# A change to a kernel

A Trainium2 kernel in Tile for eight cores. Each change is traced through the code before it is run; then its result is given, and at the end why.

## The inputs

From the reference program:

~~~python
D_MODEL = 1024
BATCH = 1
SEQ = 512
DEPTH = 1
CHUNK = 64
N_META = 16
HEAD_DIM = 64
D_MIX = D_MODEL
A_HEADS = 8
A_KV_HEADS = 2
A_GROUP = A_HEADS // A_KV_HEADS
WINDOW = 128
WINDOW_CHUNKS = WINDOW // CHUNK
B_HEADS = 8
SB_BLOCK = 128
D_FF = 2816
EPS = 1e-6
A_Q = A_HEADS * HEAD_DIM
A_KV = A_KV_HEADS * HEAD_DIM
B_W = B_HEADS * HEAD_DIM
D_IN = A_Q + 2 * A_KV + 3 * B_W
kernel_name = "hymba_swa_sink_stickbreaking_macaron"
_drawn_inputs = setup_float32
def setup_float32(seed: int = 0) -> dict:
    key = jax.random.key(0)
    ks = jax.random.split(key, 20)
    f32 = jnp.float32
    def w(k, shape, fan_in):
        return jax.random.normal(k, shape, f32) * (fan_in ** -0.5)
    def gain(k, shape):
        return 1.0 + 0.05 * jax.random.normal(k, shape, f32)
    return {
        "x": jax.random.normal(ks[0], (BATCH, SEQ, D_MODEL), f32),
        "meta_tokens": jax.random.normal(ks[1], (N_META, D_MODEL), f32),
        "ffn1_norm_g": gain(ks[2], (DEPTH, D_MODEL)),
        "ffn1_w_gate": w(ks[3], (DEPTH, D_MODEL, D_FF), D_MODEL),
        "ffn1_w_up": w(ks[4], (DEPTH, D_MODEL, D_FF), D_MODEL),
        "ffn1_w_down": w(ks[5], (DEPTH, D_FF, D_MODEL), D_FF),
        "mix_norm_g": gain(ks[6], (DEPTH, D_MODEL)),
        "w_in": w(ks[7], (DEPTH, D_MODEL, D_IN), D_MODEL),
        "q_norm_g": gain(ks[8], (DEPTH, HEAD_DIM)),
        "k_norm_g": gain(ks[9], (DEPTH, HEAD_DIM)),
        "sinks": 0.5 * jax.random.normal(ks[10], (DEPTH, A_HEADS), f32),
        "attn_out_g": gain(ks[11], (DEPTH, A_Q)),
        "sb_out_g": gain(ks[12], (DEPTH, B_W)),
        "w_o": w(ks[13], (DEPTH, D_MIX, D_MODEL), D_MIX),
        "ffn2_norm_g": gain(ks[14], (DEPTH, D_MODEL)),
        "ffn2_w_gate": w(ks[15], (DEPTH, D_MODEL, D_FF), D_MODEL),
        "ffn2_w_up": w(ks[16], (DEPTH, D_MODEL, D_FF), D_MODEL),
        "ffn2_w_down": w(ks[17], (DEPTH, D_FF, D_MODEL), D_FF),
    }
def setup_float32(seed=0):
    import zlib
    import numpy as np
    out = dict(_drawn_inputs(seed))
    spreads = {}
    factors = {'q_norm_g': 2.834, 'ffn2_norm_g': 3.951, 'sinks': 5.575}
    for name, (base, spread) in spreads.items():
        noise = np.random.default_rng([zlib.crc32(name.encode()), seed]).standard_normal(out[name].shape)
        drawn = base * np.exp(spread * noise) if base else spread * noise
        out[name] = __import__('jax').numpy.asarray(drawn.astype(out[name].dtype))
    for name, factor in factors.items():
        out[name] = (out[name] * factor).astype(out[name].dtype)
    return out
def setup_inputs():
    return {k: jnp.asarray(v).astype(jnp.bfloat16) for k, v in setup_float32(0).items()}
~~~

## The kernel

This version passes the check below. Parts that the changes do not touch are left out, as marked.

~~~python
import heapq
import ml_dtypes
import numpy as np
import concourse.bass as bass
from concourse import mybir
G = [list(range(8))]
BF = mybir.dt.bfloat16
F32 = mybir.dt.float32
AF = mybir.ActivationFunctionType
OP = mybir.AluOpType
ET = mybir.EngineType
AX = mybir.AxisListType
ALL = ("core_a", "core_b", "hbm")
EPS = 1e-6
NEG = -1e30
ZMAX = 40.0
def input_shard_spec():
    return {
        "ffn1_w_gate": (None, None, ALL),
        "ffn1_w_up": (None, None, ALL),
        "ffn1_w_down": (None, ALL, None),
        "ffn2_w_gate": (None, None, ALL),
        "ffn2_w_up": (None, None, ALL),
        "ffn2_w_down": (None, ALL, None),
        "w_o": (None, None, ALL),
        "mix_norm_g": (None, ALL),
        "sinks": (None, ALL),
    }
def _alibi_table():
    q = np.arange(128)[:, None]
    c = np.arange(128)[None, :]
    t = np.zeros((128, 320), np.float32)
    for j in range(4):
        t[:, 16 * j : 16 * j + 16] = 16 + 128 * j + q - np.arange(16)[None, :]
    t[:, 64:192] = np.where((q < 64) & (c >= 64), (q + 128) - c, 1e30)
    t[:, 192:320] = np.where((q >= 64) | (c < 64), np.abs(q - c), 1e30)
    return t
def kernel(tc, ins, outs):
    nc = tc.nc
    out = outs[0]
    NTOK = (272, 256)
    bf = ml_dtypes.bfloat16
    ident_np = np.eye(128, dtype=np.float32)
    ki, qi = np.arange(128)[:, None], np.arange(128)[None, :]
    cb = np.zeros((128, 642), np.float32)
    cb[:, 0:128] = np.where(ki >= qi, NEG, 0.0)
# ... lines 47 to 57 left out
    with (
        tc.sbuf_pool(name="sb", bufs=1) as sb,
        tc.sbuf_pool(name="wk", bufs=2) as wk,
        tc.psum_pool(name="ps", bufs=1) as ps,
    ):
        def S(shape, dt, name):
            return sb.tile(shape, dt, name=name)
        def MM(name="mm"):
            return ps.tile([128, 512], F32, name=name, tag="mm", bufs=5)
        def ST(name="st"):
            return ps.tile([128, 512], F32, name=name, tag="st", bufs=1)
        def TR(name="tr"):
            return ps.tile([128, 1024], BF, name=name, tag="tr", bufs=1)
        mm = nc.tensor.matmul
        x_sb = S([128, 4, 1024], BF, "x_sb")
        meta = S([16, 1024], BF, "meta")
        x = ins["x"][0].rearrange("(t p) d -> p t d", p=128)
        w1g, w1u = S([128, 8, 352], BF, "w1g"), S([128, 8, 352], BF, "w1u")
        w2g, w2u = S([128, 8, 352], BF, "w2g"), S([128, 8, 352], BF, "w2u")
        w1d, w2d = S([128, 3, 1024], BF, "w1d"), S([128, 3, 1024], BF, "w2d")
        w_in = S([128, 8, 6, 64], BF, "w_in")
        w_o = S([128, 8, 128], BF, "w_o")
        vec1 = S([8, 128], BF, "vec1")
        vec = S([64, 128], BF, "vec")
        I = S([128, 128], BF, "I")[:]
# ... lines 83 to 91 left out
        ss1 = [S([128, 8, 3 - h], F32, f"ss1_{h}") for h in range(2)]
        att = [S([128, 8, 256], BF, f"att{h}") for h in range(2)]
        ssa = [S([128, 8, 4], F32, f"ssa_{h}") for h in range(2)]
        h2a = [S([128, 8, 256], BF, f"h2a{h}") for h in range(2)]
        ss2 = [S([128, 8, 2], F32, f"ss2_{h}") for h in range(2)]
        rcd = [[S([128, 1024], BF, f"rcd{h}_{t}") for t in range(2)] for h in range(2)]
        fin = [[S([64, 8, 256], BF, f"fin{h}_{t}") for t in range(2)] for h in range(2)]
        h2z = [S([128, 8, 128], BF, f"h2z{h}") for h in range(2)]
        shared = [*recv, *hg, *ss1, *att, *ssa, *h2a, *ss2, *rcd[0], *rcd[1], *fin[0], *fin[1]]
        mhalf = S([128, 1], F32, "mhalf")
        eps_c = S([128, 1], F32, "eps_c")
# ... lines 103 to 106 left out
        gqk = S([128, 1], F32, "gqk")
        halfI = S([128, 128], BF, "halfI")
        xn = [S([128, 8, NTOK[h]], BF, f"xn{h}") for h in range(2)]
        act1 = [S([128, 3, NTOK[h]], BF, f"act1_{h}") for h in range(2)]
        h1T = [S([128, 256], F32, f"h1T{h}") for h in range(2)]
        qT = [S([128, 256], BF, f"qT{h}") for h in range(2)]
        kT = [S([128, NTOK[h]], BF, f"kT{h}") for h in range(2)]
        vm = S([16, 128], BF, "vm")
        vt = [S([128, 128], BF, f"vt{j}") for j in range(4)]
        act2 = [S([128, 3, 256], BF, f"act2_{h}") for h in range(2)]
        MT = [(0, 128), (128, 128), (256, 96)]
        with tc.collective(replica_groups=G, shared_outs=[t[:] for t in shared], sems=22) as cc:
            sem_i = iter(cc.sems)
            def send(dst, src, **kw):
                s = next(sem_i)
                if not isinstance(dst, bass.AP):
                    dst = dst[:]
                inc = cc.remote_dma_broadcast_einops(dst, src, remote_sem=s, **kw)
                cc.wait_inc(s, inc, acquire=[dst])
            def rs_act(dst, src, w, add=EPS):
                t = wk.tile([128, w], F32, name=f"lnr{w}")
                nc.scalar.activation(t[:], src, AF.Ln, bias=eps_c[:])
                nc.scalar.activation(dst, t[:], AF.Exp, scale=-0.5)
            def rs_pool(dst, src, w, add=EPS):
                t = wk.tile([128, w], F32, name=f"pw{w}")
                nc.vector.tensor_scalar(t[:], src, add, None, OP.add)
                nc.gpsimd.tensor_tensor(dst, t[:], mhalf[:].broadcast_to([128, w]), OP.pow)
            D = nc.sync.dma_start
            D(out=x_sb[:, 0, :], in_=x[:, 0, :])
# ... lines 136 to 142 left out
            def load_down(t, w):
                D(out=t[:, 0:2, :], in_=w[0:256, :].rearrange("(k p) f -> p k f", p=128))
                D(out=t[0:96, 2, :], in_=w[256:352, :])
            load_down(w1d, ins["ffn1_w_down"][0])
            pid = nc.sync.partition_id()
            pid_pool = nc.gpsimd.partition_id()
            D(out=cst[:], in_=d_cb[:])
            nc.vector.memset(vec[:], 1.0)
# ... lines 151 to 157 left out
            for i, o in enumerate(offs):
                D(out=w_in[:, :, i, :], in_=wi[:, :, bass.ds(o, 64)])
            D(out=slope[:], in_=d_slope[bass.ds(pid * 128, 128), :])
            D(out=sink[:], in_=ins["sinks"][:].broadcast_to([128, 1]))
            D(out=ali[:], in_=d_ali[:])
            def gate(t):
                nc.vector.memset(t, 0.0)
            def load_w2(part):
                if part == 0:
                    gate(w2g[0:1, 0:1, 0:1])
                    D(out=w2g[:], in_=ins["ffn2_w_gate"][0].rearrange("(k p) f -> p k f", p=128))
                elif part == 1:
                    gate(w2u[0:1, 0:1, 0:1])
                    D(out=w2u[:], in_=ins["ffn2_w_up"][0].rearrange("(k p) f -> p k f", p=128))
                elif part == 2:
                    gate(w_o[0:1, 0:1, 0:1])
                    gate(w_o[64:65, 0:1, 0:1])
                    wo = ins["w_o"][0]
                    D(out=w_o[0:64], in_=wo[0:512].rearrange("(r p) f -> p r f", p=64))
                    D(out=w_o[64:128], in_=wo[512:1024].rearrange("(r p) f -> p r f", p=64))
                else:
                    gate(w2d[0:1, 0:1, 0:1])
                    gate(w2d[0:1, 2:3, 0:1])
                    load_down(w2d, ins["ffn2_w_down"][0])
            dm = S([128, 512], BF, "dm")
            wps = ps.tile([128, 512], F32, name="wps")
            def warm(n, w=512):
                for _ in range(n):
                    mm(wps[:, 0:w], dm[:, 0:128], dm[:, 0:w], start=True, stop=True)
            diag = [S([128, 128], BF, f"diag{i}") for i in range(5)]
            r32 = S([128, 5], F32, "r32")
            def stat(i):
                src, n = (x_sb[:, i, :], 128) if i < 4 else (meta[:], 16)
                ss = wk.tile([128, 3], F32, name="ssx", bufs=3)
                ja = wk.tile([128, 512], BF, name="ja")
                jb = wk.tile([128, 1024], BF, name="jb")
                if i == 4:
                    nc.scalar.activation(jb[0:n], src, AF.Square, accum_out=ss[0:n, 0:1])
                    nc.vector.tensor_scalar(ss[0:n, 2:3], ss[0:n, 0:1], 1024 * EPS, None, OP.add)
                else:
                    nc.vector.tensor_tensor_reduce(ja[0:n], src[:, 0:512], src[:, 0:512], 1.0, 0.0, OP.mult, OP.add, ss[0:n, 0:1])
                    nc.scalar.activation(jb[0:n, 0:512], src[:, 512:1024], AF.Square, accum_out=ss[0:n, 1:2])
                    nc.vector.scalar_tensor_tensor(ss[0:n, 2:3], ss[0:n, 0:1], 1024 * EPS, ss[0:n, 1:2], OP.add, OP.add)
                nc.gpsimd.tensor_tensor(r32[0:n, i : i + 1], ss[0:n, 2:3], mhalf[0:n], OP.pow)
            def mkdiag(i):
                n = 128 if i < 4 else 16
                nc.vector.tensor_scalar(diag[i][0:n, 0:n], I[0:n, 0:n], r32[0:n, i : i + 1], 32.0, OP.mult, OP.mult)
            def xt(h, i, c0, plan):
                for k0, nk, dve in plan:
                    p = MM("xt")
                    for k in range(nk):
                        mm(p[:, 128 * k : 128 * k + 128], x_sb[:, i, 128 * (k0 + k) : 128 * (k0 + k + 1)], diag[i][:], start=True, stop=True)
                    if dve:
                        nc.vector.tensor_tensor(xn[h][:, k0 : k0 + nk, c0 : c0 + 128], p[:, 0 : 128 * nk].rearrange("p (k t) -> p k t", k=nk), gT1[:, k0 : k0 + nk].unsqueeze(2).broadcast_to([128, nk, 128]), OP.mult)
                    else:
                        for k in range(nk):
                            nc.scalar.activation(xn[h][:, k0 + k, c0 : c0 + 128], p[:, 128 * k : 128 * k + 128], AF.Copy, scale=gT1[:, k0 + k : k0 + k + 1])
            def xt_meta():
                p = MM("xtm")
                for k in range(8):
                    mm(p[:, 16 * k : 16 * k + 16], meta[:, 128 * k : 128 * k + 128], diag[4][0:16, 0:16], start=True, stop=True)
                nc.vector.tensor_tensor(xn[0][:, :, 0:16], p[:, 0:128].rearrange("p (k t) -> p k t", k=8), gT1[:].unsqueeze(2).broadcast_to([128, 8, 16]), OP.mult)
            def gu_tile(p, wt, xin, n, m):
                o, w = MT[m]
                for k in range(8):
                    mm(p[0:w, 0:n], wt[:, k, o : o + w], xin[:, k, :], start=(k == 0), stop=(k == 7))
            sgt = {}
            def ffn1_gu(h, kind, m):
                n, w = NTOK[h], MT[m][1]
                p = MM("gu")
                gu_tile(p, w1g if kind == "g" else w1u, xn[h], n, m)
                if kind == "g":
                    t = wk.tile([128, 272], BF, name="sg", bufs=4)
                    sgt[h, m] = t
                    nc.scalar.activation(t[0:w, 0:n], p[0:w, 0:n], AF.Silu)
                else:
                    nc.vector.tensor_tensor(act1[h][0:w, m, :], p[0:w, 0:n], sgt[h, m][0:w, 0:n], OP.mult)
            dd = {}
            def down1(h, f):
                n = NTOK[h]
                if f == 0:
                    dd[h] = sb.tile([128, 8, n], BF, name=f"d1_{h}", tag="big", bufs=2)
# ... lines 240 to 250 left out
            def reduce1(h):
                n = NTOK[h]
                p = MM("red")
                o = n - 256
                if h == 0:
                    mm(p[:, 0:16], meta_own[:], I[0:16, 0:16], start=True, stop=False)
                for t in range(2):
                    mm(p[:, o + 128 * t : o + 128 * t + 128], x_own[:, 2 * h + t, :], I, start=h == 1 and t == 0, stop=False)
                for r in range(8):
                    mm(p[:, 0:n], halfI[:], recv[h][:, r, :], start=False, stop=(r == 7))
                pj[h, "red"] = p
            def reduce_ev(h):
                n = NTOK[h]
                p = pj[h, "red"]
                pay = S([128, n], BF, f"pay1_{h}")
                sq = wk.tile([128, 272], BF, name="sq")
                pj[h, "sq"] = sq
                nc.scalar.activation(pay[:], p[:, 0:n], AF.Copy, scale=gT[:, 16:17])
                nc.scalar.activation(sq[:, 0:n], p[:, 0:n], AF.Square, scale=1 / 32)
                send(hg[h], pay[:], repeat="R p f -> S p R f")
            def reduce_keep(h):
                nc.vector.tensor_copy(h1T[h][:], pj[h, "red"][:, NTOK[h] - 256 : NTOK[h]])
            def col_sums(sq, c0s, rhs, w, name, dst):
                s = ST()
                for i, c0 in enumerate(c0s):
                    mm(s[:, w * i : w * i + w], sq[:, c0 : c0 + 128], rhs, start=True, stop=True)
                n = w * len(c0s)
                so = S([128, n], F32, name)
                nc.vector.tensor_copy(so[:], s[:, 0:n])
                send(dst, so[:], repeat="R p f -> S p R f")
            def reduce_ss(h):
                c0s = [c0 for _, c0, _ in proj_tiles(h)]
                col_sums(pj[h, "sq"], c0s, ones[:, 0:1], 1, f"so1_{h}", ss1[h])
            def sum_r(src, w):
                t = wk.tile([128, w], F32, name=f"sr{w}")
                nc.vector.tensor_reduce(t[:], src[:].rearrange("p r t -> p t r"), AX.X, OP.add)
                return t
            def proj_tiles(h):
                o = NTOK[h] - 256
                lst = [(2 * h + t, o + 128 * t, 128) for t in range(2)]
                return [(-1, 0, 16)] + lst if h == 0 else lst
            def proj_mm(h, i):
                j, c0, w = proj_tiles(h)[i]
                p = MM("pj")
                for k in range(8):
                    mm(p[0:w, 0:256], hg[h][:, k, c0 : c0 + w], w_in[:, k, 0:4, :], start=(k == 0), stop=(k == 7))
                pj[h, i] = p
            def proj_v(h, i):
                j, c0, w = proj_tiles(h)[i]
                if i == 0:
                    pj[h, "v"] = MM("pjv")
                p = pj[h, "v"]
                for k in range(8):
                    mm(p[0:w, 128 * i : 128 * i + 128], hg[h][:, k, c0 : c0 + w], w_in[:, k, 4:6, :], start=(k == 0), stop=(k == 7))
            def proj_vev(h, i):
                j, c0, w = proj_tiles(h)[i]
                dst = vm if j < 0 else vt[j]
                nc.scalar.activation(dst[:], pj[h, "v"][0:w, 128 * i : 128 * i + 128], AF.Copy, scale=pj[h, "y"][0:w, i, 1:2])
            def proj_r(h):
                nt = len(proj_tiles(h))
                ms = sum_r(ss1[h], nt)
                nc.vector.tensor_scalar(ms[:], ms[:], EPS, None, OP.add)
                pj[h, "s"] = ms
                v = wk.tile([128, 3, 4], F32, name="vn")
                nc.vector.memset(v[:], 1.0)
                nc.vector.tensor_copy(v[:, 0:nt].rearrange("p t (c a) -> p t c a", a=2)[:, :, :, 1], ms[:, 0:nt].unsqueeze(2).broadcast_to([128, nt, 2]))
                pj[h, "vn"] = v
                pj[h, "y"] = wk.tile([128, 3, 4], F32, name="yn")
            def proj_sq(h, i):
                j, c0, w = proj_tiles(h)[i]
                p = pj[h, i]
                junk = wk.tile([128, 64], BF, name="junkp")
                msq = wk.tile([128, 2], F32, name="msq", bufs=3)
                for c in range(2):
                    nc.scalar.activation(junk[0:w], p[0:w, 128 * c : 128 * c + 64], AF.Square, scale=0.125, accum_out=msq[0:w, c : c + 1])
                ms = pj[h, "s"][0:w, i : i + 1]
                v2 = pj[h, "vn"][0:w, i].rearrange("p (c a) -> p c a", a=2)
                nc.vector.scalar_tensor_tensor(v2[:, :, 0], ms.broadcast_to([w, 2]), EPS, msq[0:w], OP.mult, OP.add)
            def proj_pow(h, i0, n):
                v, y = pj[h, "vn"], pj[h, "y"]
                nc.scalar.activation(v[:, i0 : i0 + n], v[:, i0 : i0 + n], AF.Ln)
                nc.scalar.activation(y[:, i0 : i0 + n], v[:, i0 : i0 + n], AF.Exp, scale=-0.5)
            def proj_scale(h, i):
                j, c0, w = proj_tiles(h)[i]
                p, y = pj[h, i], pj[h, "y"]
                qk = wk.tile([128, 4, 64], BF, name="qk", bufs=3)
                nc.vector.tensor_tensor(qk[0:w], p[0:w, 0:256].rearrange("p (a b) -> p a b", b=64), y[0:w, i].unsqueeze(2).broadcast_to([w, 4, 64]), OP.mult)
                pj[h, "qk", i] = qk
            def proj_T(h, i):
                j, c0, w = proj_tiles(h)[i]
                if i == 0:
                    pj[h, "tr"] = TR("trq")
                    pj[h, "trk"] = ps.tile([128, 1024], BF, name="trk", tag="mm", bufs=5)
                tr, trk, qk = pj[h, "tr"], pj[h, "trk"], pj[h, "qk", i]
                o = NTOK[h] - 256
                qk2 = qk[:].rearrange("p a b -> p (a b)")
                if j >= 0:
                    nc.tensor.transpose(tr[:, c0 - o : c0 - o + 128], qk2[:, 0:128], I)
                nc.tensor.transpose(trk[:, c0 : c0 + w], qk2[0:w, 128:256], I[0:w, 0:w])
            def proj_ev(h):
                tr = pj[h, "tr"]
                nc.scalar.activation(kT[h][:], pj[h, "trk"][:, 0 : NTOK[h]], AF.Copy)
                nc.vector.tensor_scalar(qT[h][:], tr[:, 0:256], gqk[:], None, OP.mult)
            at = {}
            def key(h, b):
                if b < 0:
                    return kT[0][:, 0:16], 16, vm
                return (kT[0][:, 16 + 128 * b : 144 + 128 * b] if b < 2 else kT[1][:, 128 * (b - 2) : 128 * (b - 1)]), 128, vt[b]
            GRP = [[(1, 0), (0, 128)], [(-1, 0)]], [[(3, 0), (2, 128)], [(1, 0), (0, 256)], [(-1, 0)]]
            def gcol(h, b):
                return 128 if b == 2 * h + 1 else 0
            def b_z(h, g):
# ... lines 363 to 375 left out
                e = wk.tile([128, 512], F32, name=f"e{g}", bufs=1)
                nc.vector.tensor_scalar(e[0:n, 0:w], z[0:n, 0:w], ZMAX, None, OP.min)
                at[h, "e", g] = (e, n, w)
            def b_sp(h, g):
                e, n, w = at[h, "e", g]
                sp = wk.tile([128, 512], BF, name=f"sp{g}", bufs=1)
                nc.scalar.activation(e[0:n, 0:w], e[0:n, 0:w], AF.Exp)
                nc.scalar.activation(sp[0:n, 0:w], e[0:n, 0:w], AF.Ln, bias=1.0)
                for b, o in GRP[h][g]:
                    at[h, "sp", b] = (sp, o)
# ... lines 386 to 404 left out
            def b_dev(h, g):
                e, n, w = at[h, "e", g]
                s = at[h, "S", g]
                P = wk.tile([128, 512], F32, name="P", bufs=2)
                a = wk.tile([128, 512], BF, name=f"a{g}", bufs=1)
                nc.scalar.activation(P[0:n, 0:w], s[0:n, 0:w], AF.Exp, scale=-1.0)
                nc.vector.tensor_tensor(a[0:n, 0:w], e[0:n, 0:w], P[0:n, 0:w], OP.mult)
                for b, o in GRP[h][g]:
                    at[h, "a", b] = (a, o)
            def a_scores(h, jj):
                j = 2 * h + jj
                na = 144 if j == 0 else 272
                qa = qT[h][0:64, 128 * jj : 128 * jj + 128]
                k0, k1 = kT[0], kT[1]
                if j < 2:
                    amm = [(0, k0, 0, na)]
                elif j == 2:
                    amm = [(0, k0, 0, 16), (16, k0, 144, 128), (144, k1, 0, 128)]
                else:
                    amm = [(0, k0, 0, 16), (16, k1, 0, 256)]
                sa = MM("sa")
                for o, kt, c, w in amm:
                    mm(sa[:, o : o + w], qa, kt[0:64, c : c + w], start=True, stop=True)
                nm = wk.tile([128, 4], F32, name="nm", bufs=4)
                nc.vector.tensor_tensor_reduce(sc[j][:, 0:na], sa[:, 0:na], bias[:, j, 0:na], -1.0, sc[j][:, na : na + 1], OP.add, OP.min, nm[:, 0:1])
                at[h, "nm", jj] = nm
            def a_exp(h, jj):
                j = 2 * h + jj
                na = 144 if j == 0 else 272
                nm = at[h, "nm", jj]
                pa = wk.tile([128, 273], BF, name="pa", bufs=2)
                nc.scalar.activation(pa[:, 0 : na + 1], sc[j][:, 0 : na + 1], AF.Exp, scale=-1.0, bias=nm[:, 0:1], accum_out=nm[:, 1:2])
                at[h, "pa", jj] = pa
            def a_nrm(h, jj):
                j = 2 * h + jj
                na = 144 if j == 0 else 272
                nm, pa = at[h, "nm", jj], at[h, "pa", jj]
                nc.vector.reciprocal(nm[:, 2:3], nm[:, 1:2])
                nc.vector.tensor_scalar(pa[:, 0:na], pa[:, 0:na], nm[:, 2:3], None, OP.mult)
            def a_trans(h, jj):
                j = 2 * h + jj
                nb = 1 if j == 0 else 2
                pa = at[h, "pa", jj]
                if jj == 0:
                    at[h, "tr"] = TR("trp")
                tr = at[h, "tr"]
                b0 = 512 * jj
                for i in range(nb):
                    nc.tensor.transpose(tr[:, b0 + 128 * i : b0 + 128 * i + 128], pa[:, 16 + 128 * i : 144 + 128 * i], I)
                nc.tensor.transpose(tr[0:16, b0 + 256 : b0 + 384], pa[:, 0:16], I)
            def a_tev(h, jj):
                j = 2 * h + jj
                nb = 1 if j == 0 else 2
                tr = at[h, "tr"]
                b0 = 512 * jj
                tA = wk.tile([128, 384], BF, name="tA", bufs=2)
                nc.vector.tensor_copy(tA[:, 0 : 128 * nb], tr[:, b0 : b0 + 128 * nb])
                nc.vector.tensor_copy(tA[0:16, 256:384], tr[0:16, b0 + 256 : b0 + 384])
                at[h, "tA", jj] = tA
            def a_values(h, jj):
                if jj == 0:
                    at[h, "o"] = MM("oT")
                oT = at[h, "o"]
                j = 2 * h + jj
                nb = 1 if j == 0 else 2
                tA = at[h, "tA", jj]
                oc = slice(128 * jj, 128 * jj + 128)
                mm(oT[0:64, oc], vm[:, 0:64], tA[0:16, 256:384], start=True, stop=False)
                for i in range(nb):
                    mm(oT[0:64, oc], vt[j - nb + 1 + i][:, 0:64], tA[:, 128 * i : 128 * i + 128], start=False, stop=i == nb - 1)
            def b_values(h):
                oT = at[h, "o"]
                a, o = at[h, "a", -1]
                last = 2 * h + 1
                a0, o0 = at[h, "a", last - 1]
                mm(oT[64:128, 0:256], vt[last - 1][:, 64:128], a0[:, o0 : o0 + 256], start=True, stop=False)
                a1, o1 = at[h, "a", last]
                mm(oT[64:128, 128:256], vt[last][:, 64:128], a1[:, o1 : o1 + 128], start=False, stop=False)
                for b in range(last - 2, -1, -1):
                    a2, o2 = at[h, "a", b]
                    mm(oT[64:128, 0:256], vt[b][:, 64:128], a2[:, o2 : o2 + 256], start=False, stop=False)
                mm(oT[64:128, 0:256], vm[:, 64:128], a[0:16, o : o + 256], start=False, stop=True)
            def att_send(h):
                oT = at[h, "o"]
                pay = S([128, 256], BF, f"paya_{h}")
                sq = wk.tile([128, 272], BF, name="sq")
                nc.scalar.activation(pay[:], oT[:, 0:256], AF.Copy)
                nc.scalar.activation(sq[:, 0:256], oT[:, 0:256], AF.Square, scale=512**-0.5)
                send(att[h], pay[:], repeat="R p f -> S p R f")
                at[h, "sq"] = sq
            def att_ss(h):
                col_sums(at[h, "sq"], (0, 128), cst[:, 640:642], 2, f"soa_{h}", ssa[h])
            op = {}
            def out_mm(h):
                pA, pB = MM("pA"), MM("pB")
                for r in range(8):
                    mm(pA[:, 0:256], w_o[0:64, r, :], att[h][0:64, r, :], start=(r == 0), stop=(r == 7))
                    mm(pB[:, 0:256], w_o[64:128, r, :], att[h][64:128, r, :], start=(r == 0), stop=(r == 7))
                op[h, "p"] = pA, pB
            def out_ev(h):
                pA, pB = op[h, "p"]
                sA = wk.tile([128, 256], F32, name="sA", bufs=1)
                sB = wk.tile([128, 256], F32, name="sB", bufs=1)
                nc.vector.tensor_copy(sA[:], pA[:, 0:256])
                nc.scalar.activation(sB[:], pB[:, 0:256], AF.Copy)
                op[h, "s"] = sA, sB
            def out_r(h, rs):
                yb = wk.tile([128, 4], BF, name="yb")
                rs(yb[:], sum_r(ssa[h], 4)[:], 4)
                op[h, "yb"] = yb
            def out_rb(h):
                yb = op[h, "yb"]
                s = MM("rab")
                for c in range(2):
                    for t in range(2):
                        mm(s[:, 256 * c + 128 * t : 256 * c + 128 * t + 128], yb[:, 2 * t + c : 2 * t + c + 1].broadcast_to([128, 128]), I, start=True, stop=True)
                sA, sB = op[h, "s"]
                t1 = wk.tile([128, 256], F32, name="t1", bufs=1)
                t2 = wk.tile([128, 256], F32, name="t2", bufs=1)
                nc.vector.tensor_tensor(t1[:], sA[:], s[:, 0:256], OP.mult)
                nc.vector.tensor_tensor(t2[:], sB[:], s[:, 256:512], OP.mult)
                nc.vector.tensor_tensor(t1[:], t1[:], h1T[h][:], OP.add)
                pay = S([128, 256], BF, f"pay2_{h}")
                nc.vector.tensor_tensor(pay[:], t1[:], t2[:], OP.add)
                send(h2a[h], pay[:], repeat="R p f -> S p R f")
                op[h, "pay"] = pay
            def out_ss(h):
                sq = wk.tile([128, 272], BF, name="sq")
                nc.scalar.activation(sq[:, 0:256], op[h, "pay"][:], AF.Square, scale=1 / 32)
                op[h, "sq"] = sq
                col_sums(op[h, "sq"], (0, 128), ones[:, 0:1], 1, f"so2_{h}", ss2[h])
            f2 = {}
            def ffn2_mm(h, kind, m):
                p = MM("gu2")
                f2[h, kind, m] = p
                gu_tile(p, w2g if kind == "g" else w2u, h2a[h], 256, m)
            def ffn2_r(h, rs):
                yb = wk.tile([128, 2], BF, name="yb2")
                rs(yb[:], sum_r(ss2[h], 2)[:], 2)
                f2[h, "yb"] = yb
            def ffn2_rb(h):
                s = ST()
                for t in range(2):
                    mm(s[:, 128 * t : 128 * t + 128], f2[h, "yb"][:, t : t + 1].broadcast_to([128, 128]), I, start=True, stop=True)
                r2 = wk.tile([128, 256], BF, name="r2")
                nc.vector.tensor_copy(r2[:], s[:, 0:256])
                f2[h, "r2"] = r2
            def ffn2_g(h, m):
                w = MT[m][1]
                gr = wk.tile([128, 256], F32, name="gr", bufs=3)
                nc.vector.tensor_tensor(gr[0:w], f2[h, "g", m][0:w, 0:256], f2[h, "r2"][0:w], OP.mult)
                f2[h, "gr", m] = gr
            def ffn2_s(h, m):
                w = MT[m][1]
                t = wk.tile([128, 256], BF, name="sg2", bufs=3)
                f2[h, "sg", m] = t
                nc.scalar.activation(t[0:w], f2[h, "gr", m][0:w], AF.Silu)
                nc.vector.tensor_tensor(t[0:w], t[0:w], f2[h, "r2"][0:w], OP.mult)
            def ffn2_u(h, m):
                w = MT[m][1]
                sv = lambda ap: ap.rearrange("p (s t a) -> p s t a", t=2, a=16)
                nc.vector.tensor_tensor(
                    act2[h][0:w, m, :].rearrange("p (t s a) -> p s t a", t=2, a=16), sv(f2[h, "u", m][0:w, 0:256]), sv(f2[h, "sg", m][0:w]), OP.mult
                )
            def down2(h, t, c):
                if t == 0 and c == 0:
                    f2[h, "d"] = sb.tile([128, 2, 1024], BF, name=f"d2_{h}", tag="big", bufs=2)
                d = f2[h, "d"]
                if h == 1 and t == 1 and c == 1:
                    pp = MM("d2a"), MM("d2b")
                    for i, p in enumerate(pp):
                        for kk, (o, w) in enumerate(MT):
                            mm(p[:, 0:256], act2[h][0:w, kk, 128 * t : 128 * t + 128], w2d[0:w, kk, 512 + 256 * i : 768 + 256 * i], start=(kk == 0), stop=(kk == 2))
                    nc.vector.tensor_copy(d[:, t, 512:768], pp[0][:, 0:256])
                    nc.scalar.activation(d[:, t, 768:1024], pp[1][:, 0:256], AF.Copy)
                    send(rcd[h][t], d[:, t, :], rearrange="R (S a) f -> S (R a) f")
                    return
                p = MM("d2")
                for kk, (o, w) in enumerate(MT):
                    mm(p[:], act2[h][0:w, kk, 128 * t : 128 * t + 128], w2d[0:w, kk, 512 * c : 512 * c + 512], start=(kk == 0), stop=(kk == 2))
                if c:
                    nc.scalar.activation(d[:, t, 512 * c : 512 * c + 512], p[:], AF.Copy)
                    send(rcd[h][t], d[:, t, :], rearrange="R (S a) f -> S (R a) f")
                else:
                    nc.vector.tensor_copy(d[:, t, 512 * c : 512 * c + 512], p[:])
            def fin_own(h):
                mine = bass.ds(pid_pool * 32, 32)
                for q in range(4):
                    dst = h2z[h][:, 2 * q : 2 * q + 2, q::4].rearrange("p i (t a) -> p i t a", t=2)
                    nc.gpsimd.tensor_copy(dst, h2a[h][:, 2 * q : 2 * q + 2, mine].rearrange("p i (t a) -> p i t a", t=2))
            def fin_res(h):
                p = MM("res")
                for i in range(8):
                    mm(p[:, 128 * (i % 2) : 128 * (i % 2) + 128], h2z[h][:, i, :], I, start=i == 0, stop=i == 7)
                res = S([128, 256], F32, f"res{h}")
                nc.scalar.activation(res[:], p[:, 0:256], AF.Copy)
                f2[h, "res"] = res
                f2[h, "o"] = S([128, 256], BF, f"o{h}")
            def final(h, t):
                p = MM("fin")
                rows = slice(64 * t, 64 * t + 64)
                for q in range(4):
                    mm(p[rows, 0:256], cst[:, 384 + 64 * q : 448 + 64 * q], rcd[h][t][:, 256 * q : 256 * q + 256], start=q == 0, stop=q == 3, tile_position=(0, 64 * t))
                o = f2[h, "o"][rows]
                nc.vector.tensor_tensor(o, p[rows, 0:256], f2[h, "res"][rows], OP.add)
                send(fin[h][t], o, repeat="R p f -> S p R f")
                dst = out[0, 256 * h : 256 * h + 256, :].rearrange("(r u a) d -> u r (a d)", u=2, a=16)[t]
                nc.sync.dma_start(out=dst.rearrange("r (p c) -> p r c", c=256), in_=fin[h][t][:])
            def spread(t0, t1, fns):
                n = len(fns)
                for i, f in enumerate(fns):
                    yield t0 + (t1 - t0) * i / max(n, 1)
                    f()
            L = lambda f, *a: lambda: f(*a)
            GU0 = [("g", 0), ("g", 1), ("g", 2), ("u", 0), ("u", 1), ("u", 2)]
            GU = [("g", 0), ("u", 0), ("g", 1), ("u", 1), ("g", 2), ("u", 2)]
            rsA = rs_act
            def chain0():
# ... lines 623 to 631 left out
                mkdiag(0)
                pv = TR("pv")
                nc.tensor.transpose(pv[:, 0:8], vec1[:], I[0:8, 0:8])
                nc.vector.tensor_copy(gT1[:], pv[:, 0:8])
                mkdiag(1)
                stat(4)
                warm(2)
                xt(0, 0, 16, [(0, 4, True), (4, 4, False)])
                mkdiag(4)
                xt(0, 1, 144, [(0, 4, True)])
                xt_meta()
                xt(0, 1, 144, [(4, 2, True), (6, 2, False)])
                yield from spread(5.0, 10.8, [L(ffn1_gu, 0, *a) for a in GU0])
                yield from spread(13.7, 17.0, [L(down1, 0, f) for f in range(8)])
# ... lines 646 to 709 left out
                yield 40
                out_mm(0)
                yield 40.2
                out_r(0, rs_pool)
                out_ev(0)
                yield 42
                out_rb(0)
                yield 42.2
                out_ss(0)
                ffn2_r(0, rs_pool)
                yield 46
                ffn2_mm(0, "g", 0)
                ffn2_mm(0, "g", 1)
                yield 46.2
                ffn2_rb(0)
                ffn2_g(0, 0)
                ffn2_s(0, 0)
                yield 47
                ffn2_g(0, 1)
                ffn2_s(0, 1)
                ffn2_mm(0, "g", 2)
                yield 49.2
                ffn2_mm(0, "u", 0)
                ffn2_g(0, 2)
                ffn2_s(0, 2)
                ffn2_u(0, 0)
                ffn2_mm(0, "u", 1)
                ffn2_u(0, 1)
                yield 50.2
                ffn2_mm(0, "u", 2)
                ffn2_u(0, 2)
                fin_own(0)
                down2(0, 0, 0)
                down2(0, 0, 1)
                yield 52.1
                down2(0, 1, 0)
                down2(0, 1, 1)
                fin_res(0)
                yield 55.1
                final(0, 0)
                yield 56.1
                final(0, 1)
            def chain1():
                yield 5.5
                stat(2)
# ... lines 755 to 757 left out
                mkdiag(3)
                plan = [(0, 4, True), (4, 4, False)]
                yield 12.7
                xt(1, 2, 0, plan)
# ... lines 762 to 832 left out
                yield 46.5
                out_r(1, rs_pool)
                out_mm(1)
                yield 47.1
                out_ev(1)
                yield 49
                out_rb(1)
                yield 50.1
                out_ss(1)
                ffn2_r(1, rs_pool)
                yield 52
                ffn2_mm(1, "g", 0)
                ffn2_rb(1)
                ffn2_mm(1, "g", 1)
                ffn2_g(1, 0)
                ffn2_s(1, 0)
                ffn2_g(1, 1)
                ffn2_s(1, 1)
                yield 53
                ffn2_mm(1, "g", 2)
                ffn2_g(1, 2)
                ffn2_s(1, 2)
                ffn2_mm(1, "u", 0)
                ffn2_u(1, 0)
                yield 55.2
                ffn2_mm(1, "u", 1)
                ffn2_u(1, 1)
                yield 56
                fin_own(1)
                ffn2_mm(1, "u", 2)
                ffn2_u(1, 2)
                yield 66
                down2(1, 0, 0)
                down2(1, 0, 1)
                fin_res(1)
                down2(1, 1, 0)
                down2(1, 1, 1)
                warm(3)
                yield 69
                final(1, 0)
                warm(2)
                final(1, 1)
            def prep():
                yield 8.5
                for h in range(2):
                    nc.gpsimd.memset(h2z[h][:], 0.0)
                nc.gpsimd.tensor_copy(meta_own[:], meta[:, bass.ds(pid_pool * 128, 128)])
                nc.gpsimd.tensor_copy(x_own[:], x_sb[:, :, bass.ds(pid_pool * 128, 128)])
                yield 13.6
                nc.vector.tensor_scalar(halfI[:], I, 0.5, None, OP.mult)
                pv = TR("pv2")
                nc.tensor.transpose(pv[:, 0:64], vec[:], I[0:64, 0:64])
                nc.vector.tensor_copy(gT[:], pv[:, 0:64])
                nc.vector.scalar_tensor_tensor(gqk[:], gT[:, 17:18], 0.125, gT[:, 18:19], OP.mult, OP.mult)
                nc.vector.memset(gqk[64:128], 0.125)
                yield 18.5
                nc.vector.tensor_scalar(bias[:, :, 0:16], ali[:, 0:64].rearrange("p (j m) -> p j m", m=16), slope[:], None, OP.mult)
                nc.vector.tensor_scalar(bias[:, 0, 16:144], ali[:, 192:320], slope[:], None, OP.mult)
                for j in range(1, 4):
                    nc.vector.tensor_scalar(bias[:, j, 16:272], ali[:, 64:320], slope[:], None, OP.mult)
                for j in range(4):
                    na = 144 if j == 0 else 272
                    nc.vector.tensor_scalar(sc[j][:, na : na + 1], sink[:], -1.0, None, OP.mult)
                fold = lambda e, w, k: L(e.tensor_scalar, w[:, k, :], w[:, k, :], gT[:, 8 + k : 9 + k], None, OP.mult)
                yield from spread(22.0, 24.5, [fold(nc.vector, w2g, k) for k in range(8)])
                yield from spread(30.1, 31.2, [fold(nc.vector, w2u, k) for k in range(3, 8)])
                yield from spread(33, 36, [L(nc.gpsimd.tensor_scalar, w_o[:, k, :], w_o[:, k, :], gT[:, 32 + k : 33 + k], None, OP.mult) for k in range(8)])
                yield from spread(36, 37, [fold(nc.gpsimd, w2u, k) for k in range(3)])
            with tc.manual_schedule(engines={ET.PE, ET.Activation, ET.DVE, ET.Pool}):
                q = []
# ... lines 903 to 911 left out
~~~

## The check

Each version is built for the chip and then run in the instruction-level simulator with its race detector on. The run must end, and the outputs must be finite and agree with the reference within bounds. A version can fail by a data race, a semaphore race, a deadlock, NaN or inf, wrong values, a read of memory that it has not written, or a refusal by the build. The simulator fills memory that was never written with NaN and refuses most reads of bytes that still belong to an earlier tile. Tile gives a tile its slot at its first write; tiles of one tag take their slots in the order in which the code first writes them, while other ready work may be reordered; a deadlock over slots is found when the kernel is built.

## Change 1, to the kernel above

~~~diff
--- before.py
+++ after.py
@@ -113,7 +113,7 @@
         kT = [S([128, NTOK[h]], BF, f"kT{h}") for h in range(2)]
         vm = S([16, 128], BF, "vm")
         vt = [S([128, 128], BF, f"vt{j}") for j in range(4)]
-        act2 = [S([128, 3, 256], BF, f"act2_{h}") for h in range(2)]
+        act2 = [[S([128, 3, 128], BF, f"act2_{h}{t}") for t in range(2)] for h in range(2)]
         MT = [(0, 128), (128, 128), (256, 96)]
         with tc.collective(replica_groups=G, shared_outs=[t[:] for t in shared], sems=22) as cc:
             sem_i = iter(cc.sems)
@@ -497,35 +497,38 @@
             op = {}
             def out_mm(h):
                 pA, pB = MM("pA"), MM("pB")
-                for r in range(8):
-                    mm(pA[:, 0:256], w_o[0:64, r, :], att[h][0:64, r, :], start=(r == 0), stop=(r == 7))
-                    mm(pB[:, 0:256], w_o[64:128, r, :], att[h][64:128, r, :], start=(r == 0), stop=(r == 7))
+                for t in range(2):
+                    c = slice(128 * t, 128 * t + 128)
+                    for r in range(8):
+                        mm(pA[:, c], att[h][0:64, r, c], w_o[0:64, r, :], start=(r == 0), stop=(r == 7))
+                        mm(pB[:, c], att[h][64:128, r, c], w_o[64:128, r, :], start=(r == 0), stop=(r == 7))
                 op[h, "p"] = pA, pB
             def out_ev(h):
                 pA, pB = op[h, "p"]
-                sA = wk.tile([128, 256], F32, name="sA", bufs=1)
-                sB = wk.tile([128, 256], F32, name="sB", bufs=1)
+                sA = wk.tile([128, 256], BF, name="sA", bufs=1)
+                sB = wk.tile([128, 256], BF, name="sB", bufs=1)
                 nc.vector.tensor_copy(sA[:], pA[:, 0:256])
                 nc.scalar.activation(sB[:], pB[:, 0:256], AF.Copy)
                 op[h, "s"] = sA, sB
             def out_r(h, rs):
-                yb = wk.tile([128, 4], BF, name="yb")
-                rs(yb[:], sum_r(ssa[h], 4)[:], 4)
-                op[h, "yb"] = yb
+                y = wk.tile([128, 4], F32, name="yo")
+                rs(y[:], sum_r(ssa[h], 4)[:], 4)
+                dg = wk.tile([128, 4, 128], BF, name="dg", bufs=1)
+                for i in range(4):
+                    if i % 2:
+                        nc.scalar.activation(dg[:, i, :], I, AF.Copy, scale=y[:, i : i + 1])
+                    else:
+                        nc.vector.tensor_scalar(dg[:, i, :], I, y[:, i : i + 1], None, OP.mult)
+                op[h, "dg"] = dg
             def out_rb(h):
-                yb = op[h, "yb"]
+                dg, (sA, sB) = op[h, "dg"], op[h, "s"]
                 s = MM("rab")
-                for c in range(2):
-                    for t in range(2):
-                        mm(s[:, 256 * c + 128 * t : 256 * c + 128 * t + 128], yb[:, 2 * t + c : 2 * t + c + 1].broadcast_to([128, 128]), I, start=True, stop=True)
-                sA, sB = op[h, "s"]
-                t1 = wk.tile([128, 256], F32, name="t1", bufs=1)
-                t2 = wk.tile([128, 256], F32, name="t2", bufs=1)
-                nc.vector.tensor_tensor(t1[:], sA[:], s[:, 0:256], OP.mult)
-                nc.vector.tensor_tensor(t2[:], sB[:], s[:, 256:512], OP.mult)
-                nc.vector.tensor_tensor(t1[:], t1[:], h1T[h][:], OP.add)
+                for t in range(2):
+                    c = slice(128 * t, 128 * t + 128)
+                    mm(s[:, c], sA[:, c], dg[:, 2 * t, :], start=True, stop=False)
+                    mm(s[:, c], sB[:, c], dg[:, 2 * t + 1, :], start=False, stop=True)
                 pay = S([128, 256], BF, f"pay2_{h}")
-                nc.vector.tensor_tensor(pay[:], t1[:], t2[:], OP.add)
+                nc.vector.tensor_tensor(pay[:], s[:, 0:256], h1T[h][:], OP.add)
                 send(h2a[h], pay[:], repeat="R p f -> S p R f")
                 op[h, "pay"] = pay
             def out_ss(h):
@@ -534,64 +537,63 @@
                 op[h, "sq"] = sq
                 col_sums(op[h, "sq"], (0, 128), ones[:, 0:1], 1, f"so2_{h}", ss2[h])
             f2 = {}
-            def ffn2_mm(h, kind, m):
+            def f_mm(h, kind, t):
                 p = MM("gu2")
-                f2[h, kind, m] = p
-                gu_tile(p, w2g if kind == "g" else w2u, h2a[h], 256, m)
-            def ffn2_r(h, rs):
-                yb = wk.tile([128, 2], BF, name="yb2")
-                rs(yb[:], sum_r(ss2[h], 2)[:], 2)
-                f2[h, "yb"] = yb
-            def ffn2_rb(h):
-                s = ST()
-                for t in range(2):
-                    mm(s[:, 128 * t : 128 * t + 128], f2[h, "yb"][:, t : t + 1].broadcast_to([128, 128]), I, start=True, stop=True)
-                r2 = wk.tile([128, 256], BF, name="r2")
-                nc.vector.tensor_copy(r2[:], s[:, 0:256])
-                f2[h, "r2"] = r2
-            def ffn2_g(h, m):
-                w = MT[m][1]
-                gr = wk.tile([128, 256], F32, name="gr", bufs=3)
-                nc.vector.tensor_tensor(gr[0:w], f2[h, "g", m][0:w, 0:256], f2[h, "r2"][0:w], OP.mult)
-                f2[h, "gr", m] = gr
-            def ffn2_s(h, m):
-                w = MT[m][1]
-                t = wk.tile([128, 256], BF, name="sg2", bufs=3)
-                f2[h, "sg", m] = t
-                nc.scalar.activation(t[0:w], f2[h, "gr", m][0:w], AF.Silu)
-                nc.vector.tensor_tensor(t[0:w], t[0:w], f2[h, "r2"][0:w], OP.mult)
-            def ffn2_u(h, m):
-                w = MT[m][1]
-                sv = lambda ap: ap.rearrange("p (s t a) -> p s t a", t=2, a=16)
-                nc.vector.tensor_tensor(
-                    act2[h][0:w, m, :].rearrange("p (t s a) -> p s t a", t=2, a=16), sv(f2[h, "u", m][0:w, 0:256]), sv(f2[h, "sg", m][0:w]), OP.mult
-                )
+                f2[h, kind, t] = p
+                w = w2g if kind == "g" else w2u
+                for k in range(8):
+                    mm(p[:, 0:352], h2a[h][:, k, 128 * t : 128 * t + 128], w[:, k, :], start=(k == 0), stop=(k == 7))
+            def f_r(h, rs):
+                y = wk.tile([128, 2], F32, name="y2")
+                rs(y[:], sum_r(ss2[h], 2)[:], 2)
+                f2[h, "y"] = y
+            def f_s(h, t):
+                sg = wk.tile([128, 352], BF, name="sg2")
+                f2[h, "sg", t] = sg
+                nc.scalar.activation(sg[:], f2[h, "g", t][:, 0:352], AF.Silu, scale=f2[h, "y"][:, t : t + 1])
+            def f_a(h, t):
+                a = wk.tile([128, 352], BF, name="ac2")
+                f2[h, "a", t] = a
+                nc.vector.scalar_tensor_tensor(a[:], f2[h, "u", t][:, 0:352], f2[h, "y"][:, t : t + 1], f2[h, "sg", t][:], OP.mult, OP.mult)
+            def f_T(h, t):
+                a = f2[h, "a", t]
+                if t == 0:
+                    f2[h, "T"] = TR("trf")
+                pt = f2[h, "T"]
+                pu = ps.tile([128, 1024], BF, name="trg", tag="st", bufs=1)
+                for c in range(2):
+                    nc.tensor.transpose(pt[:, 256 * t + 128 * c : 256 * t + 128 * c + 128], a[:, 128 * c : 128 * c + 128], I)
+                nc.tensor.transpose(pu[0:96, 0:128], a[:, 256:352], I)
+                nc.vector.tensor_copy(act2[h][t][:, 0:2, :], pt[:, 256 * t : 256 * t + 256].rearrange("p (c n) -> p c n", c=2))
+                nc.scalar.activation(act2[h][t][0:96, 2, :], pu[0:96, 0:128], AF.Copy)
             def down2(h, t, c):
                 if t == 0 and c == 0:
                     f2[h, "d"] = sb.tile([128, 2, 1024], BF, name=f"d2_{h}", tag="big", bufs=2)
                 d = f2[h, "d"]
+                a = act2[h][t]
                 if h == 1 and t == 1 and c == 1:
                     pp = MM("d2a"), MM("d2b")
                     for i, p in enumerate(pp):
                         for kk, (o, w) in enumerate(MT):
-                            mm(p[:, 0:256], act2[h][0:w, kk, 128 * t : 128 * t + 128], w2d[0:w, kk, 512 + 256 * i : 768 + 256 * i], start=(kk == 0), stop=(kk == 2))
+                            mm(p[:, 0:256], a[0:w, kk, :], w2d[0:w, kk, 512 + 256 * i : 768 + 256 * i], start=(kk == 0), stop=(kk == 2))
                     nc.vector.tensor_copy(d[:, t, 512:768], pp[0][:, 0:256])
                     nc.scalar.activation(d[:, t, 768:1024], pp[1][:, 0:256], AF.Copy)
                     send(rcd[h][t], d[:, t, :], rearrange="R (S a) f -> S (R a) f")
                     return
                 p = MM("d2")
                 for kk, (o, w) in enumerate(MT):
-                    mm(p[:], act2[h][0:w, kk, 128 * t : 128 * t + 128], w2d[0:w, kk, 512 * c : 512 * c + 512], start=(kk == 0), stop=(kk == 2))
+                    mm(p[:], a[0:w, kk, :], w2d[0:w, kk, 512 * c : 512 * c + 512], start=(kk == 0), stop=(kk == 2))
                 if c:
                     nc.scalar.activation(d[:, t, 512 * c : 512 * c + 512], p[:], AF.Copy)
                     send(rcd[h][t], d[:, t, :], rearrange="R (S a) f -> S (R a) f")
                 else:
                     nc.vector.tensor_copy(d[:, t, 512 * c : 512 * c + 512], p[:])
             def fin_own(h):
-                mine = bass.ds(pid_pool * 32, 32)
+                mine = bass.ds(pid_pool * 16, 16)
                 for q in range(4):
                     dst = h2z[h][:, 2 * q : 2 * q + 2, q::4].rearrange("p i (t a) -> p i t a", t=2)
-                    nc.gpsimd.tensor_copy(dst, h2a[h][:, 2 * q : 2 * q + 2, mine].rearrange("p i (t a) -> p i t a", t=2))
+                    src = h2a[h][:, 2 * q : 2 * q + 2, :].rearrange("p i (t m) -> p i t m", t=2)
+                    nc.gpsimd.tensor_copy(dst, src[:, :, :, mine])
             def fin_res(h):
                 p = MM("res")
                 for i in range(8):
@@ -608,7 +610,7 @@
                 o = f2[h, "o"][rows]
                 nc.vector.tensor_tensor(o, p[rows, 0:256], f2[h, "res"][rows], OP.add)
                 send(fin[h][t], o, repeat="R p f -> S p R f")
-                dst = out[0, 256 * h : 256 * h + 256, :].rearrange("(r u a) d -> u r (a d)", u=2, a=16)[t]
+                dst = out[0, 256 * h + 128 * t : 256 * h + 128 * t + 128, :].rearrange("(r a) d -> r (a d)", a=16)
                 nc.sync.dma_start(out=dst.rearrange("r (p c) -> p r c", c=256), in_=fin[h][t][:])
             def spread(t0, t1, fns):
                 n = len(fns)
@@ -716,32 +718,26 @@
                 out_rb(0)
                 yield 42.2
                 out_ss(0)
-                ffn2_r(0, rs_pool)
+                f_r(0, rs_pool)
                 yield 46
-                ffn2_mm(0, "g", 0)
-                ffn2_mm(0, "g", 1)
+                f_mm(0, "g", 0)
+                f_mm(0, "u", 0)
                 yield 46.2
-                ffn2_rb(0)
-                ffn2_g(0, 0)
-                ffn2_s(0, 0)
+                f_s(0, 0)
+                f_a(0, 0)
                 yield 47
-                ffn2_g(0, 1)
-                ffn2_s(0, 1)
-                ffn2_mm(0, "g", 2)
+                f_mm(0, "g", 1)
+                f_s(0, 1)
                 yield 49.2
-                ffn2_mm(0, "u", 0)
-                ffn2_g(0, 2)
-                ffn2_s(0, 2)
-                ffn2_u(0, 0)
-                ffn2_mm(0, "u", 1)
-                ffn2_u(0, 1)
+                f_mm(0, "u", 1)
+                f_T(0, 0)
+                f_a(0, 1)
                 yield 50.2
-                ffn2_mm(0, "u", 2)
-                ffn2_u(0, 2)
                 fin_own(0)
                 down2(0, 0, 0)
                 down2(0, 0, 1)
                 yield 52.1
+                f_T(0, 1)
                 down2(0, 1, 0)
                 down2(0, 1, 1)
                 fin_res(0)
@@ -839,32 +835,25 @@
                 out_rb(1)
                 yield 50.1
                 out_ss(1)
-                ffn2_r(1, rs_pool)
+                f_r(1, rs_pool)
                 yield 52
-                ffn2_mm(1, "g", 0)
-                ffn2_rb(1)
-                ffn2_mm(1, "g", 1)
-                ffn2_g(1, 0)
-                ffn2_s(1, 0)
-                ffn2_g(1, 1)
-                ffn2_s(1, 1)
+                f_mm(1, "g", 0)
+                f_s(1, 0)
                 yield 53
-                ffn2_mm(1, "g", 2)
-                ffn2_g(1, 2)
-                ffn2_s(1, 2)
-                ffn2_mm(1, "u", 0)
-                ffn2_u(1, 0)
-                yield 55.2
-                ffn2_mm(1, "u", 1)
-                ffn2_u(1, 1)
-                yield 56
+                f_mm(1, "u", 0)
+                f_a(1, 0)
                 fin_own(1)
-                ffn2_mm(1, "u", 2)
-                ffn2_u(1, 2)
-                yield 66
+                yield 54
+                f_mm(1, "g", 1)
+                f_s(1, 1)
+                f_T(1, 0)
+                yield 56.2
+                f_mm(1, "u", 1)
+                f_a(1, 1)
+                fin_res(1)
                 down2(1, 0, 0)
                 down2(1, 0, 1)
-                fin_res(1)
+                f_T(1, 1)
                 down2(1, 1, 0)
                 down2(1, 1, 1)
                 warm(3)
~~~

### Trace

1. Hunks in order.
 - `act2`: two [128,3,256] tiles become four [128,3,128].
 - `out_mm`: operands swapped, loop over t; banks pA and pB.
 - `out_ev`: `sA`, `sB` become bf16.
 - `out_r`: fp32 `yo`, new `dg` [128,4,128] with bufs=1, written by ACT and DVE.
 - `out_rb`: four matmuls into "rab", one DVE add; `t1`, `t2` gone.
 - The `ffn2_*` functions become `f_mm`, `f_r`, `f_s`, `f_a`, `f_T`; tags mm, tr, st, sg2, ac2, y2.
 - `down2` reads `act2[h][t]`.
 - `fin_own` takes 16 columns per token tile.
 - `final` gets a new output view.
 - Both chains: new order, and `fin_res(1)` moves earlier.

2. `mm(pA[:, c], att[h][0:64, r, c], w_o[0:64, r, :], ...)`: lhsT is [64 dims, 128 tokens], rhs [64 dims, 128 features], so the output is [128 tokens, 128 features] at columns 128t. Does the `start` at t=1 damage t=0? The group at t=0 ended at r=7 with all eight products added. The Trainium skill's PSUM page says `first_mm` clears bits over the bank, not data, and nothing adds to columns 0:128 afterwards. Rows 0:64 and 64:128 are different row tiles, which must not write one bank at once; pA and pB are separate tiles, hence separate banks.

3. `out_r`: `ssa[h]` is [128,8,4]. `col_sums` with w=2 puts column 2t+c for token tile t and branch c, with tokens on partitions (`sq[:, c0:c0+128]` is lhsT). `sum_r` keeps that order. So `dg[:, 2t, :]` is the diagonal for branch A of tile t, and 2t+1 is for B. The old code paired 2t+c with `sA` when c=0, the same pairing. The pow writes all four columns of `y` before any `dg` write. The ACT scale and the DVE scalar are fp32 [128,1] SBUF operands; `I` is a bf16 SBUF operand.

4. `out_rb`: `mm(s[:, c], sA[:, c], dg[:, 2 * t, :], start=True, stop=False)` computes sA^T times diag, giving [features, tokens], each token scaled. The B product is added with `start=False` directly after. At t=1 the start clears bits, but the t=0 sum is finished. All 256 columns read are written. `h1T` is [features, 256 tokens] because `reduce1` transposes `x_own` through `I`, so the add matches. That add has one PSUM input and one SBUF input, which is legal. All matmul operands are bf16.

5. Can `dg` with bufs=1 block? The first `dg` is last read by `out_rb(0)` at 42; the second is first written in `out_r(1)` at 46.5, later on each queue. `sA` and `sB`: read at 42, rewritten at 47.1. No later instruction stands between a slot and its release.

6. `f_mm`: lhsT `h2a[h][:, k, 128t:128t+128]`, rhs `w[:, k, :]` of 352 columns. The output is [128 tokens, 352] fp32, 1408 bytes, inside a bank. Trips k=0, 4 and 7 start, add and end the group.
`f_s` computes silu(g·y[:, t]), and `f_a` computes (u·y)·sg with PSUM in0, an SBUF scalar and SBUF in1. The old path had silu(g·r)·r·u, which is the same. `ss2` is [128,8,2] with tokens on partitions, so `y[:, t:t+1]` is the token's own statistic.

7. `f_T`: bf16 transposes of `a[:, 0:128]` and `a[:, 128:256]` go to `pt` at 256t and 256t+128. `a[:, 256:352]` gives `pu[0:96, 0:128]`. Feature chunks 0, 1 and 2 land as act2 chunks 0, 1, 2 with 128, 128 and 96 rows, agreeing with MT and with `load_down` (`t[0:96, 2, :]`). `down2` reads `a[0:w, kk, :]` with w=96 for kk=2; nothing unwritten is read. The PSUM page says unit-step, even runs on 4-byte boundaries land correctly; these runs are 128 long at even offsets.
The second write into `pt` at t=1 clears bits only, and bf16 transposes never add. The DVE copy of t=0 is a reader of the same bank, and Tile serializes such a pair of engines.

8. Is the tr slot held over another user? `trf(0)`: first write at 49.2, last read in `f_T(0,1)` at 52.1. `trf(1)`: first write at 54. The other TR users are `pv`, `pv2`, `trq` and `trp`. The attention of half 1 feeds `out_mm(1)` at 46.5, so its transposes precede 49.2.
The st slot, in the printed schedule lines: `out_ss(0)` at 42.2, `trg` at 49.2, `out_ss(1)` at 50.1, `trg` at 52.1, 54 and after 56.2. Each is drained inside its own function. [128,1024] bf16 and [128,512] fp32 both occupy 2 KiB.

9. Could the five mm slots lock? In merged order: g00, u00 (46, read at 46.2), pA1, pB1 (46.5, read at 47.1), g01 (47, read at once), rab1 (49), u01 (49.2, read by `f_a(0,1)`), d2 tiles drained in place, g10 (52), two d2 tiles and res (52.1), u10 (53), g11 (54), fin tiles (55.1, 56.1), u11 (56.2). Before 47.1 the live ones are at most g00, u00, pA1, pB1 and g01: exactly five, and g00, u00 have readers already issued. The next tile, rab1, follows `out_ev(1)`. No allocation waits for an instruction placed behind it.
SBUF rings: sg01 is read at 49.2 and sg10 reuses sg00's slot; a11 at 56.2 follows the read of a01 at 52.1. Growth: `dg`, `yo`, `ac2` and `y2` come in, while `t1`, `t2`, `gr`, `r2` and half of `sA`, `sB` go; the total falls.

10. Does token order still match? Formerly tile t held tokens 32s+16t+a; now it holds 128t+16s+a. `send(rcd[h][t], ..., "R (S a) f -> S (R a) f")` gives rank S rows 16S+a of tile t. `fin_own` now splits h2a's 256 columns as (t m) and takes `mine` = 16·pid, 16 long: tokens 128t+16·pid+a, written at h2z columns 64t+4a+q as before. The output view starts at row 256h+128t and splits (r a): rank r has rows 16r+a. For r=0, t=1, h=0 that is rows 128..143 on both sides; for r=7, t=1, h=1 it is 496..511. All 512 rows are covered once. The source access has free dims 2, 2, 16, the same count as `dst`.

11. Semaphores: `send` calls remain one each in `out_rb`, `col_sums`, `down2` with c=1, and `final`. The 22 and their use are not altered. `fin_res(1)` reads h2z after `fin_own(1)` at 53; the zero fill is from 8.5. `d2_1` still follows `d2_0` in tag "big".

12. Precision: `sA`, `sB` and `dg` round to bf16 once, while the sum is fp32 and the payload was already bf16. The earlier `yb` was bf16 too, so the error stays of the same size. `gr` no longer exists and the statistics are now fp32.

13. Left-out lines of `chain0`, `down1`, `b_z` and `b_decay` are not judged; the printed hunks do not change them. The riskiest new access is the shared `pt` tile, first written at 49.2 and again at 52.1 with `trf(1)` behind it at 54; it closes with the copy `nc.vector.tensor_copy(act2[h][t][:, 0:2, :], ...)` inside each `f_T`. The token permutation closes with `src[:, :, :, mine]`. No fault was found, so the forecast is a pass, with residual risk in numeric bounds and unseen schedule lines.

Verdict before the run: it passes the check (chance of passing: 86 in 100).

### Result

The version passed the check.

## Why change 1 passed

A near version deadlocked:

~~~text
concourse.bass_interp.DeadlockException: Deadlock detected!
Tile st_1221 (needed by I-1222, InstMatmult from kernel.py::276) is waiting for a slot of tag 'st' (without tag= or offset=, a tile's tag is its name) of pool 'ps' (bufs=1); all of that tag's slots are held by trg_1211.
If the tiles on a line above must be live at the same time, raise bufs= for their tag or give some of them another tag.
Core 0, ins I-1223, InstMatmult from kernel.py::276 deadlocked waiting for instruction I-1222, InstMatmult from kernel.py::276 to start in instruction I-1223
[cut]
~~~

From that version to this one:

~~~diff
--- before.py
+++ after.py
@@ -559,11 +559,12 @@
                 a = f2[h, "a", t]
                 if t == 0:
-                    f2[h, "T"] = TR("trf"), ps.tile([128, 1024], BF, name="trg", tag="st", bufs=1)
-                pt, pu = f2[h, "T"]
+                    f2[h, "T"] = TR("trf")
+                pt = f2[h, "T"]
+                pu = ps.tile([128, 1024], BF, name="trg", tag="st", bufs=1)
                 for c in range(2):
                     nc.tensor.transpose(pt[:, 256 * t + 128 * c : 256 * t + 128 * c + 128], a[:, 128 * c : 128 * c + 128], I)
-                nc.tensor.transpose(pu[0:96, 128 * t : 128 * t + 128], a[:, 256:352], I)
+                nc.tensor.transpose(pu[0:96, 0:128], a[:, 256:352], I)
                 nc.vector.tensor_copy(act2[h][t][:, 0:2, :], pt[:, 256 * t : 256 * t + 256].rearrange("p (c n) -> p c n", c=2))
-                nc.scalar.activation(act2[h][t][0:96, 2, :], pu[0:96, 128 * t : 128 * t + 128], AF.Copy)
+                nc.scalar.activation(act2[h][t][0:96, 2, :], pu[0:96, 0:128], AF.Copy)
             def down2(h, t, c):
                 if t == 0 and c == 0:
~~~

The weakest place was the `st` tag, which has `bufs=1` and is shared by `col_sums` (through `ST()`) and the new `trg` tile. In the near version one `trg` was created at t=0 and kept in `f2[h, "T"]` for `f_T(h, 1)`. For half 0 it was first written at 49.2 and still needed at 52.1. Between them, at 50.1, `out_ss(1)` calls `col_sums`, whose `s = ST()` needs the same slot.

The message says so: `st_1221`, needed by an `InstMatmult`, waits for tag `st`, all of it held by `trg_1211`. The message names no half, but line 276 is the `mm` in `col_sums`, and `out_ss(1)` is the only `col_sums` call that falls between the two `f_T` calls of one half, so these are `out_ss(1)` and half 0's `trg`. The tile's later transpose stood behind the blocked matmul in the code's order, so the slot could not be released.

In this version `pu = ps.tile([128, 1024], BF, name="trg", tag="st", bufs=1)` is made in each `f_T` call and its only reader, `nc.scalar.activation(act2[h][t][0:96, 2, :], pu[0:96, 0:128], AF.Copy)`, closes the call. That read is issued before 50.1, so the slot's release no longer stands behind the matmul of `out_ss(1)`. `trf` still spans both calls under `tr`, but no printed `TR` request falls between them. Values hold because `mine` takes 16 columns per token tile, matching the output view.

The trace in hindsight. The forecast was right. Step 8 decided it: it listed the `st` users in the printed schedule lines in time order and closed with "Each is drained inside its own function", the very property the near version lacked. Step 13 names `pt` under `tr` as the riskiest access; the near run shows it was `pu` under `st`.
Step 9's five is an upper bound that counts g00 and u00 as still held while their reads finish. Those readers are issued at 46.2, before pA1 exists, so in issue order the peak there is three; either count fits the five slots.
Step 8's claim on half 1's attention transposes rested partly on left-out schedule lines. The result settles the left-out lines, the slot order and the numeric bounds for the simulator; the chip is not run.

To carry over. When a new PSUM tile joins a one-slot tag, list every user of that tag in merged schedule order and check that no other user's first write falls between the tile's first write and its last read.
